# A change to a kernel

A Trainium2 kernel in Tile. Each change is traced through the code before it is run; then its result is given, and at the end why.

## The inputs

From the reference program:

~~~python
D_MODEL = 1024
BATCH = 1
SEQ = 256
DEPTH = 2
ATT_HEADS = 4
ATT_DIM = 64
ATT_QK = ATT_HEADS * 2 * ATT_DIM
ATT_WIDTH = ATT_HEADS * 2 * ATT_DIM
ROT_DIM = ATT_DIM // 4
ROPE_THETA = 500000.0
Q_BLOCK = 128
GDN_HEADS = 4
GDN_DK = 128
GDN_DV = 128
GDN_WIDTH = GDN_HEADS * GDN_DV
GDN_CONV_CH = 2 * GDN_HEADS * GDN_DK + GDN_WIDTH
CONV_K = 4
GDN_CHUNK = 64
IN_COLS = 2 * ATT_QK + ATT_WIDTH + GDN_CONV_CH + GDN_WIDTH + 2 * GDN_HEADS + 2 * D_MODEL
D_FF = 2816
N_EXPERTS = 8
TOP_K = 2
D_EXPERT = 3584
MOE_BLOCK = 256
NORM_EPS = 1e-6
MAX_POS_OFFSET = 4096
kernel_name = 'hybrid_diffattn_gdn_moe_block'
~~~

The reference program's inputs, by name, type and shape:

~~~text
x: float32 [1, 256, 1024]
positions: int32 [1, 256]
norm_mix_w: float32 [2, 1024]
w_in: float32 [2, 1024, 5640]
q_norm_w: float32 [2, 64]
k_norm_w: float32 [2, 64]
lam_vec: float32 [2, 4, 64]
subln_w: float32 [2, 128]
conv_w: float32 [2, 4, 1536]
a_log: float32 [2, 4]
dt_bias: float32 [2, 4]
gdn_norm_w: float32 [2, 128]
w_branch_a: float32 [2, 512, 1024]
w_branch_b: float32 [2, 512, 1024]
w_out: float32 [2, 1024, 1024]
norm_ffn_w: float32 [2, 1024]
ffn_w_gate_up: float32 [1, 1024, 5632]
ffn_w_down: float32 [1, 2816, 1024]
router_w: float32 [1, 1024, 8]
router_b: float32 [1, 8]
moe_w_gate_up: float32 [1, 8, 1024, 7168]
moe_w_down: float32 [1, 8, 3584, 1024]
~~~

## The kernel

This version passes the check below. Parts that the changes do not touch are left out, as marked.

~~~python
import math
from contextlib import ExitStack
import numpy as np
import concourse.bass as bass
import concourse.bacc as bacc
import concourse.tile as tile
from concourse import mybir
from concourse.bass_utils import run_bass_kernel_spmd
F32 = mybir.dt.float32
F32R = mybir.dt.float32r
I32 = mybir.dt.int32
AF = mybir.ActivationFunctionType
ALU = mybir.AluOpType
AX = mybir.AxisListType
P = 128
S = 256
NB = S // P
# ... lines 18 to 25 left out
UNIT = 2048
# ... lines 27 to 30 left out
N_EXP = 8
D_EXP = 3584
# ... lines 33 to 35 left out
LEVELS = (1, 2, 4, 8, 16)
K_TRI, K_IOTA, K_JLT, K_ROPE, K_TOK, K_KEPT = 0, 256, 384, 448, 456, 460
K_MUP, K_MLO, K_LEV = 0, 256, 512
K_POS = K_KEPT + K_LEV + 128 * len(LEVELS)
K_COLS = K_POS + 3 * N_EXP
# ... lines 41 to 65 left out
class Even:
    def __init__(self, pool, small):
        self.pool, self.small = pool, small
    def tile(self, shape, dtype, past=0, **kw):
        n = math.prod(shape[1:])
        if past:
            return self.pool.tile([shape[0], n + 128], dtype, **kw)[:, past:past + n].rearrange("p (a b) -> p a b", a=shape[1])
        return (self.small if n % 64 else self.pool).tile(shape, dtype, **kw)
def build(ctx, tc, nc, A, out, upto=99):
    whp = hp = None
    PSUM = bass.MemoryType.PSUM
    cp = Even(ctx.enter_context(tc.tile_pool(name="cp", bufs=1)), ctx.enter_context(tc.tile_pool(name="cs", bufs=1)))
    rawp = ctx.enter_context(tc.tile_pool(name="rawp", bufs=NRAW))
    cb = ctx.enter_context(tc.tile_pool(name="cb", bufs=1))
    V, T, G, SC = nc.vector, nc.tensor, nc.gpsimd, nc.scalar
# ... lines 81 to 85 left out
    K = cp.tile([P, K_KEPT], F32, name="K")
# ... lines 87 to 93 left out
        return pp.tile(shape, F32, tag="a", bufs=3, name=name)
    def psb(shape, name):
        return pp.tile(shape, F32, tag="b", bufs=3, name=name)
    def psc(shape, name, which=None):
# ... lines 98 to 100 left out
        return pp.tile(shape, F32, tag=f"c{which}", bufs=1, name=name)
# ... lines 102 to 119 left out
    def write(b, n):
        ns = slice(512 * n, 512 * (n + 1))
        nc.sync.dma_start(out[0, b * P:(b + 1) * P, ns], x[:, b, ns])
    pieces = [1]
    def split(raw_ap, shape, name):
        h = whp.tile(shape, F32R, tag="wh", name=f"wh_{name}")
        lo = whp.tile(shape, F32R, tag="wl", name=f"wl_{name}")
# ... lines 127 to 132 left out
    def block(tag, name, shape=(P, UNIT), dtype=F32):
        return cb.tile(list(shape), dtype, tag=tag, name=name)
    ring, nraw, halves = [None] * NRAW, [0], [2]
    def load(src):
# ... lines 137 to 139 left out
        if tag is None:
            raw = rawp.tile([P, UNIT], F32, tag="raw", name=name)
        else:
            raw = block(tag, name)
# ... lines 144 to 148 left out
    class Parts:
# ... lines 150 to 154 left out
        def __init__(self, pool, l):
            self.pool, self.turns = pool, {}
            self.blocks = {f"c{i}": block(f"c{i}", f"blk{l}{i}") for i in range(8)}
        def tile(self, shape, dtype, name, tag=None, **kw):
            tag = tag or name
            if tag not in self.PLACES:
                return self.pool.tile(shape, dtype, name=name, tag=tag, **kw)
            i = self.turns.get(tag, 0)
            self.turns[tag] = i + 1
            where, o = self.PLACES[tag][i % len(self.PLACES[tag])]
            v = self.blocks[where][0:shape[0], o:o + math.prod(shape[1:])]
            dims = "abcd"[:len(shape) - 1]
            return v.rearrange(f"p ({' '.join(dims)}) -> p {' '.join(dims)}", **dict(zip(dims, shape[1:])))
    def weight_cols(w, u0, nk, name):
        subs = []
        for u in range(nk // 4):
            raw = load(w[u0 + u]).rearrange("p (k n) -> p k n", k=4)
            for s in range(2):
                h, lo = split(raw[:, 2 * s:2 * s + 2, :], [P, 2, 512], f"{name}_{u}_{s}")
                subs.append((4 * u + 2 * s, h, lo))
        return subs
    def weight_rows(w, u, name):
        raw = load(w[u]).rearrange("p (k n) -> p k n", k=2)
        return [split(raw[:, s, :], [P, D], f"{name}_{s}") for s in range(2)]
    class Stream:
        def __init__(self, chunks):
            self.chunks = chunks
            self.units = [(c, u) for c in chunks for u in range(c["nk"] // 4)]
            self.raws, self.subs = [], []
# ... lines 184 to 187 left out
        def split_to(self, n):
            while len(self.subs) < min(n, 2 * len(self.units)):
# ... lines 190 to 192 left out
                raw = self.raws[i // 2][:, 2 * (i % 2):2 * (i % 2) + 2, :]
                self.subs.append(split(raw, [P, 2, 512], f"{c['name']}_{u}_{i % 2}"))
        def run(self, done, now):
            i = 0
            for c in self.chunks:
# ... lines 198 to 201 left out
                if c["held"]:
                    self.split_to(i + nk // 2)
                    for b in range(NB):
                        o = ps[b].rearrange("p a s -> p (a s)")
                        bs = slice(b * P, (b + 1) * P)
                        for k in range(nk):
                            wh, wl = (w[:, k % 2, :] for w in self.subs[i + k // 2])
# ... lines 209 to 213 left out
                for s in range(0 if c["held"] else nk // 2):
                    self.split_to(i + 3)
                    wh, wl = self.subs[i]
                    i += 1
                    for t in range(4):
                        if tok:
# ... lines 220 to 222 left out
                            first, last = k == 0, k == nk - 1
# ... lines 224 to 226 left out
                        else:
                            o = ps[t // 2][:, t % 2, :]
                            q = slice(t * P, (t + 1) * P)
                            for kk in range(2):
                                k = 2 * s + kk
                                first, last = k == 0, k == nk - 1
# ... lines 233 to 240 left out
        live = [[g(done, now), 0.0, None] for g in chains]
# ... lines 242 to 270 left out
    def wstat(subs, act, nt, ps, nk):
        ah, al = act
        for k0, wh, wl in subs:
            for t in range(nt):
                o = ps[t // 2][:, t % 2, :]
                cs_ = slice(t * P, (t + 1) * P)
                for kk in range(2):
                    k = k0 + kk
                    first, last = k == 0, k == nk - 1
# ... lines 280 to 284 left out
        V.tensor_scalar(a, src, scale, eps, op0=ALU.mult, op1=ALU.add)
# ... lines 286 to 291 left out
        G.tensor_tensor(y, a, m.to_broadcast(shape), op=ALU.pow)
        return y
    def norm_scale(pool, tag, bufs):
        ss = pool.tile([P, NB, 2], F32, name="nss")
        for n in range(2):
            ns = slice(512 * n, 512 * (n + 1))
# ... lines 298 to 319 left out
        for kp in range(KD // 2):
# ... lines 321 to 331 left out
        V.tensor_scalar(rc, r, math.sqrt(D), None, op0=ALU.mult)
# ... lines 333 to 369 left out
        c3 = float(np.float32(TWO_PI - c1 - c2))
        MAGIC = 12582912.0
        for i, (off, add) in enumerate(((0.25, math.pi / 2), (0.0, 0.0))):
# ... lines 373 to 384 left out
    def mixer(l, mp):
# ... lines 386 to 409 left out
        def conv(c, dst):
            def evict(ps):
                for i in range(2):
                    acc = mp.tile([P, 2, S], F32, tag="cv", bufs=2, name="cacc")
# ... lines 414 to 444 left out
            on = mp.tile([P, HEADS, P], F32, name="on", **tmp)
# ... lines 446 to 452 left out
        def gdn_pre(done, now):
# ... lines 454 to 482 left out
            eq = mp.tile([P, NB, HEADS], F32, name="eq")
# ... lines 484 to 530 left out
        def solve(b):
            def chain(done, now):
# ... lines 533 to 541 left out
                V.tensor_tensor(Sb, idb, Nb, op=ALU.subtract)
                V.transpose(Tb.rearrange("p h c -> p (h c)"), Sb.rearrange("p h c -> p (h c)"))
                for i in range(1, len(LEVELS)):
# ... lines 545 to 549 left out
                    X = mp.tile([P, HEADS, P], F32, tag=f"X{b}", name="X")
                    SC.copy(X, pX)
                    yield 0.85, 1.3
                    pT = psb([P, HEADS, P], "pT")
                    for h in range(HEADS):
                        mm(pT[:, h, :], Si[:, b, h, :], X[:, h, :], True, True)
                    V.tensor_tensor(Tb, Tb, pT, op=ALU.subtract)
# ... lines 557 to 559 left out
                X = mp.tile([P, HEADS, P], F32, tag=f"X{b}", name="X")
                pT = psb([P, HEADS, 32], "pT")
                pairs = [(slice(q, q + 32), slice(q + 32, q + 64)) for q in (0, 64)]
                for a, c in pairs:
                    for h in range(HEADS):
                        mm(pX[c, h, :], src[a, h, c], Ti[a, b, h, a], True, True)
                    SC.copy(X[c, :, 0:32], pX[c])
                yield 0.43, 1.3
                for a, c in pairs:
                    for h in range(HEADS):
                        mm(pT[c, h, :], Si[c, b, h, c], X[c, h, 0:32], True, True)
# ... lines 571 to 573 left out
                top, low = slice(0, 64), slice(64, P)
# ... lines 575 to 577 left out
                X = mp.tile([P, HEADS, P], F32, tag=f"X{b}", name="X")
                SC.copy(X[low, :, top], pX[low])
                yield 0.43, 1.3
                pS = psb([P, HEADS, 64], "pS")
                for h in range(HEADS):
                    mm(pS[top, h, :], X[low, h, top], Si[low, b, h, low], True, True)
# ... lines 584 to 587 left out
        def gdn_qk(done, now):
# ... lines 589 to 599 left out
            done["A"] = now[0] + 1.5
        def gdn_post(done, now):
            yield "cv"
            for b in range(NB):
# ... lines 604 to 606 left out
                V.tensor_tensor(vm[:, b, :, :], pv, sk[:, b, :, None].to_broadcast([P, HEADS, P]), op=ALU.mult)
# ... lines 608 to 614 left out
            V.tensor_tensor(vn[:, 0, :, :], U1, beta[:, 0, :, None].to_broadcast([P, HEADS, P]), op=ALU.mult)
# ... lines 616 to 620 left out
            V.tensor_tensor(R, vm[:, 1, :, :], pR, op=ALU.subtract)
            yield 0.85, 1.3
            yield "A"
# ... lines 624 to 632 left out
            V.tensor_tensor(vn[:, 1, :, :], pU2, beta[:, 1, :, None].to_broadcast([P, HEADS, P]), op=ALU.mult)
# ... lines 634 to 644 left out
            for b, turn in enumerate((turn0, turn1)):
                pt_ = turn()
                bs = slice(b * P, (b + 1) * P)
# ... lines 648 to 650 left out
                V.tensor_tensor(obl[:, :, bs], u, obh[:, :, bs], op=ALU.subtract)
# ... lines 652 to 656 left out
        def qk_evict(m):
            def evict(ps):
                rs = mp.tile([P, NB, 8], F32, tag="rs", bufs=2, name="rs")
                for b in range(NB):
# ... lines 661 to 664 left out
                    V.tensor_reduce(rs[:, b, :], sq, axis=AX.X, op=ALU.add)
                rq, _ = rsqrt(mp, rs, [P, NB, 8], 1.0 / 64, EPS, "q")
                for b in range(NB):
                    t = qt[b][:, m, :, :]
                    V.tensor_tensor(t, t, rq[:, b, :, None].to_broadcast([P, 8, 64]), op=ALU.mult)
                    G.tensor_tensor(t, t, qkw[:, l, m, None, :].to_broadcast([P, 8, 64]), op=ALU.mult)
# ... lines 671 to 674 left out
        def attention(done, now):
            yield "ak"
            for b in range(NB):
                q16 = qt[b].rearrange("p m g d -> p (m g) d")
                x1, x2 = q16[:, :, 0:8], q16[:, :, 8:16]
                c_ = cs[:, 0, b, None, :].to_broadcast([P, 16, 8])
                s_ = cs[:, 1, b, None, :].to_broadcast([P, 16, 8])
# ... lines 682 to 687 left out
                V.tensor_tensor(x1, rc, rb_, op=ALU.subtract)
# ... lines 689 to 699 left out
            def scores(h):
                pr_ = mp.tile([P, 2, S + P], F32, tag="pr_", bufs=2, name="pr_")
                st = mp.tile([P, 2, 2, NB], F32, tag="st", bufs=3, name="st")
                for m in range(2):
                    ms = slice(64 * m, 64 * m + 64)
# ... lines 705 to 709 left out
                V.tensor_reduce(st[:, 0, :, 0], pr_[:, :, 0:P], axis=AX.X, op=ALU.max)
                V.tensor_reduce(st[:, 0, :, 1], pr_[:, :, P:P + S], axis=AX.X, op=ALU.max)
                V.tensor_scalar(st[:, 0], st[:, 0], -0.125, None, op0=ALU.mult)
                for m in range(2):
                    for b in range(NB):
                        q = slice(0, P) if b == 0 else slice(P, P + S)
                        SC.activation(pr_[:, m, q], pr_[:, m, q], AF.Exp, bias=st[:, 0, m, b:b + 1], scale=0.125,
                                      accum_out=st[:, 1, m, b:b + 1])
                V.reciprocal(st[:, 1], st[:, 1])
                V.tensor_scalar(st[:, 1, 1, :], st[:, 1, 1, :], nlam[:, l:l + 1], None, op0=ALU.mult)
                for b in range(NB):
                    q = slice(0, P) if b == 0 else slice(P, P + S)
# ... lines 722 to 746 left out
            for b in range(NB):
                for h in range(HEADS):
                    hs = slice(h * P, (h + 1) * P)
# ... lines 750 to 756 left out
            for b in range(NB):
                pt_ = turns[b]()
                bs = slice(b * P, (b + 1) * P)
                SC.activation(oa[:, 0, :, bs], pt_, AF.Copy, scale=subw[:, l:l + 1])
                V.scalar_tensor_tensor(oa[:, 1, :, bs], pt_, subw[:, l:l + 1], oa[:, 0, :, bs], op0=ALU.mult, op1=ALU.subtract)
                yield 0.8, 1.5 * (1 - b)
            done["oa"] = now[0] + 1.6
        def z_evict(ps):
            for i in range(2):
                q = slice(2 * i, 2 * i + 2)
# ... lines 767 to 772 left out
        def gate_evict(g, c):
            def evict(ps):
                tag, bufs = ((("t4", 2), ("kT", 1)), (("t4", 2), ("qT", 1)))[g][c]
                t = sg[g, c] = mp.tile([P, HEADS, S], F32, tag=tag, bufs=bufs, name=f"sg{g}{c}")
                for i in range(2):
                    q = slice(2 * i, 2 * i + 2)
# ... lines 779 to 782 left out
        def yb_evict(c):
            def evict(ps):
                t = sg[1, c]
                for i in range(2):
                    q = slice(2 * i, 2 * i + 2)
                    V.scalar_tensor_tensor(t[:, q, :], t[:, q, :], 1.0, ps[i], op0=ALU.add, op1=ALU.mult)
            return evict
        def ya_evict(c):
            def evict(ps):
# ... lines 792 to 795 left out
                for i in range(2):
                    q = slice(2 * i, 2 * i + 2)
                    q2 = slice(4 * c + 2 * i, 4 * c + 2 * i + 2)
# ... lines 799 to 801 left out
                    V.scalar_tensor_tensor(ml[:, q2, :], ga[:, q, :], 0.5, mh[:, q2, :], op0=ALU.mult, op1=ALU.subtract)
# ... lines 803 to 809 left out
        def chunk(name, w, u0, nk, a, tok, evict, lat, need=None, held=False):
            return dict(name=name, w=w, u0=u0, nk=nk, act=a, tok=tok, evict=evict, lat=lat, need=need, held=held)
        class Late:
            def __init__(self, d, *keys):
                self.d, self.keys = d, keys
# ... lines 815 to 817 left out
        wa, wb, wo = A["w_branch_a"][l], A["w_branch_b"][l], A["w_out"][l]
        stream = Stream([
# ... lines 820 to 828 left out
            chunk("ga1", wi, U_GA + 2, KD, act, False, gate_evict(0, 1), 2.0, "A"),
            chunk("gb1", wi, U_GB + 2, KD, act, False, gate_evict(1, 1), 2.0, "A"),
# ... lines 831 to 835 left out
            chunk("wo1", wo, 2, KD, Late(mg, "h", "l"), True, out_evict(1), 0.0, held=True),
        ])
        stream.load_to(3)
        M = mp.tile([P, K_POS - K_KEPT], F32, name="M")
        if l == 0:
            late_constants()
        nc.sync.dma_start(M, A["consts"][:, K_KEPT:K_POS])
# ... lines 843 to 846 left out
    def ffn(l, fp):
        wg, wd = A["ffn_w_gate_up"], A["ffn_w_down"]
# ... lines 849 to 858 left out
        def down(c, ah, al):
            w2 = weight_rows(wd, c, f"fd{c}")
            steps = [(s, n, b) for s in range(2) for n in range(2) for b in range(NB)]
            if 2 * c + 1 == nff - 1:
                steps.sort(key=lambda t: t[1:])
            for s, n, b in steps:
                wh, wl = w2[s]
                first, last = c + s == 0, 2 * c + s == nff - 1
                bs, ns = slice(b * P, (b + 1) * P), slice(512 * n, 512 * (n + 1))
                mm(po[b][n], ah[:, s, bs], wh[:, ns], first, False)
                mm(po[b][n], ah[:, s, bs], wl[:, ns], False, False)
                mm(po[b][n], al[:, s, bs], wh[:, ns], False, last)
        pend = None
        for c in range(nff // 2):
            pg, pu = [bank(f"pf{i}") for i in range(2)]
            wstat(weight_cols(wg, 2 * c, KD, f"fg{c}"), act, 4, [pg, pu], KD)
            gt = fp.tile([P, 2, S], F32, tag="gt", bufs=2, name="gt")
            up = fp.tile([P, 2, S], F32, tag="up", bufs=2, name="up")
            V.tensor_tensor(gt, pg, rB, op=ALU.mult)
            SC.activation(gt, gt, AF.Silu)
            V.tensor_tensor(up, pu, rB, op=ALU.mult)
            V.tensor_tensor(gt, gt, up, op=ALU.mult)
            ah = fp.tile([P, 2, S], F32R, tag="ah", bufs=3, name="ah")
            al = fp.tile([P, 2, S], F32R, tag="al", bufs=3, name="al")
            SC.copy(ah, gt)
            V.tensor_tensor(al, gt, ah, op=ALU.subtract)
            if pend:
                down(*pend)
            pend = (c, ah, al)
        down(*pend)
        with tc.high_priority():
            for n in range(2):
                for b in range(NB):
                    xs = x[:, b, 512 * n:512 * (n + 1)]
                    V.tensor_tensor(xs, xs, po[b][n], op=ALU.add)
    def moe(l, ep, wp, dram):
        NS, E = P, N_EXP
        nch = D_EXP // 512
# ... lines 897 to 911 stand in the diff
                        pin(SC.copy(h, raw))
                    self.raws.append(raw)
                    self.his.append(h)
            def lo(self, n):
                while len(self.los) < min(n, len(self.srcs)):
                    i = len(self.los)
                    self.hi(i + 1)
                    raw, h = self.raws[i], self.his[i]
                    if i % 3 == 0:
# ... lines 921 to 927 stand in the diff
                self.lo(i + 3)
                return self.his[i], self.los[i]
        who = ep.tile([P, E], I32, name="who")
        number = [0] + [None] * (E - 1)
        def source(name, q, u):
            if number[q] is None:
                number[q] = nc.values_load(who[0:1, q:q + 1], engines=[mybir.EngineType.SP], min_val=0, max_val=E - 1)
            return A[name][number[q], u]
        def sources(order):
            srcs, prev = [], []
            for q, c in order:
                srcs += [("moe_w_gate_up", q, u + i) for u in (2 * c, 14 + 2 * c) for i in range(2)] + prev
                prev = [("moe_w_down", q, 2 * c + i) for i in range(2)]
# ... lines 941 to 948 stand in the diff
            V.tensor_scalar(wn, wn, math.sqrt(D), None, op0=ALU.mult)
            rw = ep.tile([P, KD, E], F32, name="rw")
# ... lines 951 to 969 stand in the diff
            slot = ep.tile([P, NB, E], F32, name="slot")
            def scores(b, n):
                ns = slice(512 * n, 512 * (n + 1))
                ps = psb([P, 4, P], "pnt")
                for i in range(4):
                    T.transpose(ps[:, i, :], x[:, b, (4 * n + i) * P:(4 * n + i + 1) * P], ident)
                SC.copy(hT[:, 4 * n:4 * n + 4, b * P:(b + 1) * P], ps)
                sq = ep.tile([P, 512], F32, tag="eah", bufs=1, name="nsq")
                SC.activation(sq, x[:, b, ns], AF.Square, accum_out=ss[:, b, n:n + 1])
                for k in range(4 * n, 4 * n + 4):
                    mm(pl[b], hT[:, k, b * P:(b + 1) * P], rw[:, k, :], k == 0, k == KD - 1)
            def choose(b):
                c = slice(b, b + 1)
                V.scalar_tensor_tensor(a[:, c], ss[:, b, 0:1], D * EPS, ss[:, b, 1:2], op0=ALU.add, op1=ALU.add)
                G.tensor_tensor(r[:, c], a[:, c], mhalf, op=ALU.pow)
                V.scalar_tensor_tensor(lg[:, b, :], pl[b], r[:, c], rb, op0=ALU.mult, op1=ALU.add)
                lj, le = lg[:, b, None, :].to_broadcast([P, E, E]), lg[:, b, :, None].to_broadcast([P, E, E])
                V.tensor_tensor(eq[:, b], lj, le, op=ALU.is_equal)
                V.tensor_tensor(gt[:, b], lj, le, op=ALU.is_gt)
                V.tensor_tensor(eq[:, b], eq[:, b], jlt, op=ALU.mult)
                V.tensor_tensor(gt[:, b], gt[:, b], eq[:, b], op=ALU.add)
                V.tensor_reduce(rank[:, b, :], gt[:, b], axis=AX.X, op=ALU.add)
                V.tensor_scalar(sel[:, b, :], rank[:, b, :], 1.5, None, op0=ALU.is_lt)
                pc = psa([P, E], "pc")
# ... lines 994 to 997 left out
                V.tensor_tensor(slot[:, b, :], sel[:, b, :], pc, op=ALU.mult)
                for n in range(2):
                    ns = slice(512 * n, 512 * (n + 1))
                    SC.activation(xs[b][:, ns], xs[b][:, ns], AF.Copy, scale=r[:, c])
            def weigh(b, n):
                ns = slice(512 * n, 512 * (n + 1))
                (G, V)[n].tensor_tensor(xs[b][:, ns], x[:, b, ns], wn[:, ns], op=ALU.mult)
            for b in range(NB):
                scores(b, 0)
                weigh(b, 0)
            for b in range(NB):
                scores(b, 1)
                weigh(b, 1)
# ... lines 1011 to 1018 stand in the diff
            G.tensor_copy(iota2[:, HALF * i:HALF * (i + 1)], iota[:, 0:HALF])
        G.tensor_tensor(halves2, ident[:, 0:HALF], ident[:, HALF:P], op=ALU.add)
        held = ep.tile([P, NB, E, 3], F32, name="held")
        xd = dram.tile([S, D], F32, name="xd")
# ... lines 1023 to 1072 stand in the diff
                sl = ep.tile([P, NB, E], F32, name="slot2")
                for b in range(NB):
                    V.tensor_tensor(sl[:, b, :], slotp[:, b, :], kp[:, 8:16], op=ALU.subtract)
                xt = [ep.tile([P, D], F32, tag=("xs0", "hTf")[b], name=f"xt{b}") for b in range(NB)]
                for b in range(NB):
                    nc.sync.dma_start(xt[b], xd[b * P:(b + 1) * P, :])
            order = [v for q in range(E) for v in one(q)] if off else pairs
            ws = Weights(sources(order), "o") if off else W
            used = [0]
            def gather(e):
                GM = ep.tile([P, NB, NS], F32, tag="GM", bufs=2, name="GM")
                early, half = not off and e == 0, not off and few(e)
                for b in range(NB):
                    place = slot0[:, b, :] if early else sl[:, b, e:e + 1]
                    V.tensor_tensor(GM[:, b], iota0 if early else iota2 if half else iota, place.to_broadcast([P, NS]), op=ALU.is_equal)
                xg = rows = None
                if not off and e:
                    ph = psb([P, 3], "pheld")
                    for b in range(NB):
                        mm(ph, GM[:, b], held[:, b, e, :], b == 0, b == NB - 1)
# ... lines 1093 to 1096 left out
                    empty = K[:, K_TOK + 2:K_TOK + 3]
                    V.tensor_tensor(rows[:, 1:2], rows[:, 1:2], empty, op=ALU.mult)
                    V.tensor_tensor(rows[:, 0:1], rows[:, 0:1], rows[:, 1:2], op=ALU.subtract)
# ... lines 1100 to 1102 left out
                    G.indirect_dma_start(out=xg[0:n, :], out_offset=None, in_=xd[:, :],
                                         in_offset=bass.IndirectOffsetOnAxis(ap=ri[0:n, 0:1], axis=0))
                    rows = (ri, rows)
                def turn():
                    n = HALF if half else P
                    hs = ep.tile([P, KD, 2, n], F32R, tag="hTf" if half else "hTe", bufs=1 if half else 2, name="hTe")
                    for kq in range(0, KD, 4):
# ... lines 1110 to 1117 left out
                        pin(SC.copy(hs[:, kq:kq + 4, 0, :], pg_))
                        pin(V.tensor_tensor(hs[:, kq:kq + 4, 1, :], pg_, hs[:, kq:kq + 4, 0, :], op=ALU.subtract))
                    return hs, GM, rows
                return turn
            def unit(k):
                used[0] += 1
                return [w.rearrange("p (k n) -> p k n", k=k) for w in ws.take(used[0] - 1)]
            def mp(o, lhsT, rhs, start, stop):
                pin(T.matmul(o, lhsT, rhs, start=start, stop=stop))
            def products(o, parts, wh, wl, first, last):
                if len(parts) == 1:
                    mp(o, parts[0], wh, first, False)
                    mp(o, parts[0], wl, False, last)
                else:
                    mp(o, parts[0], wh, first, False)
                    mp(o, parts[0], wl, False, False)
                    mp(o, parts[1], wh, False, last)
            def gu(hTe, half, name):
                ps = psa([P, 512], f"p{name}")
                for u in range(2):
                    wh, wl = unit(4)
                    for kk in range(4):
                        k = 4 * u + kk
                        parts = [hTe[:, k].rearrange("p a s -> p (a s)")] if half else [hTe[:, k, 0, :], hTe[:, k, 1, :]]
# ... lines 1142 to 1157 stand in the diff
                for n in range(2):
                    pin(SC.activation(ys[:, 512 * n:512 * (n + 1)], py[n], AF.Copy, scale=w[:, 2:3]))
                n = HALF if half else P
                for r in range(0, P, n):
                    G.indirect_dma_start(out=acc[:, :], out_offset=bass.IndirectOffsetOnAxis(ap=ri[0:n, 1:2], axis=0),
                                         in_=ys[r:r + n, :], in_offset=None, compute_op=ALU.add)
            def turned_one_hot(GMe):
                pgt = psb([P, S], "pgt")
                for b in range(NB):
                    pin(T.transpose(pgt[:, b * P:(b + 1) * P], GMe[:, b, :], ident))
                GT = ep.tile([P, S], F32R, tag="GT", bufs=1, name="GT")
                pin(V.tensor_copy(GT, pgt))
                return GT
# ... lines 1171 to 1178 stand in the diff
                        pso = psb([P, 512], "pso")
                        mm(pso, GT[:, b * P:(b + 1) * P], yh, True, False)
                        mm(pso, GT[:, b * P:(b + 1) * P], yl, False, True)
                        V.scalar_tensor_tensor(x[:, b, ns], pso, gate[:, b, e:e + 1], x[:, b, ns],
                                               op0=ALU.mult, op1=ALU.add)
                        if e == E - 1:
# ... lines 1185 to 1196 stand in the diff
                down(e, c, act, st["py"])
                if c == nch - 1:
                    if st["rows"]:
                        add_rows(st["rows"], st["half"], st["py"])
                    else:
                        scatter(e, st["GT"], st["py"])
                    if not off and e == 0:
                        for b in range(NB):
                            nc.scalar.dma_start(acc[b * P:(b + 1) * P, :], x[:, b, :])
                    if not off and e == E - 2:
                        for b in range(NB):
                            nc.gpsimd.dma_start(x[:, b, :], acc[b * P:(b + 1) * P, :])
            states, turns = {}, {}
            for v, (e, c) in enumerate(order):
                if c == 0:
                    hTe, GMe, rows = have.pop(e)
                    half = not off and few(e)
                    if off or e in (0, E - 1):
# ... lines 1215 to 1220 stand in the diff
                g = ep.tile([P, 512], F32, tag="egt", bufs=1, name="egt")
                pin(SC.activation(g, pg_, AF.Copy if st["half"] else AF.Silu))
                pu_ = gu(st["hTe"], st["half"], f"u{e}")
                if st["half"]:
                    up = ep.tile([P, 512], F32, tag="eup", bufs=1, name="eup")
                    pin(SC.copy(up, pu_))
                else:
                    pin(V.tensor_tensor(g, pu_, g, op=ALU.mult))
                todo = {} if not off else {1: ("get", e + 1), 4: ("turn", e + 1)}
                if not off:
                    if e == 0:
                        todo = {1: ("get", 1), 3: ("turn", 1), 4: ("get", 2), 6: ("turn", 2)}
                    elif st["half"]:
                        todo = {1: ("get", e + 1), 3: ("turn", e + 1), 4: ("get", e + 2), 6: ("turn", e + 2)}
                what, q = todo.get(c, (None, E))
                if q < E and what == "get":
                    turns[q] = gather(q)
                elif q < E:
# ... lines 1239 to 1241 left out
                if st["half"]:
                    pt_ = psb([P, 2, 4, HALF], "pef")
                    for i, r in enumerate((g, up)):
                        for t in range(4):
                            pin(T.matmul(pt_[:, i, t, :], r[:, t * P:(t + 1) * P], halves2, start=i + t == 0, stop=i + t == 4))
                    sg = ep.tile([P, 4, HALF], F32, tag="GT", bufs=1, name="esg")
                    pin(SC.activation(sg, pt_[:, 0], AF.Silu))
                    pin(V.tensor_tensor(sg, pt_[:, 1], sg, op=ALU.mult))
                    a2 = ep.tile([P, 4, 2, HALF], F32R, tag="ea2", bufs=1, name="ea2")
                    def parts(a2=a2, sg=sg):
                        pin(SC.copy(a2[:, :, 0, :], sg))
                        pin(V.tensor_tensor(a2[:, :, 1, :], sg, a2[:, :, 0, :], op=ALU.subtract))
                    later.append(parts)
                    act = [a2.rearrange("p t a s -> p t (a s)")]
                else:
                    pt_ = psb([P, 4, NS], "pet")
                    for t in range(4):
                        pin(T.transpose(pt_[:, t, :], g[:, t * P:(t + 1) * P], ident))
                    act = [ep.tile([P, 4, NS], F32R, tag=t, bufs=1, name=t) for t in ("eah", "eal")]
                    pin(SC.copy(act[0], pt_))
                    pin(V.tensor_tensor(act[1], pt_, act[0], op=ALU.subtract))
                if c == 0:
                    if st["half"]:
                        st["py"] = [psa([P, 512], "pya"), psb([P, 512], "pyb")]
                    else:
                        st["py"] = [psc([P, 512], f"py{n}", n) for n in range(2)]
                pend.append((st, e, c, act))
                if c == nch - 3 and not st["rows"]:
                    st["GT"] = turned_one_hot(st["GM"])
            finish()
        experts(0)
        most = nc.values_load(cint[0:1, 0:1], min_val=0, max_val=S)
        with tc.If(most > NS):
            experts(NS)
    with ExitStack() as early:
        hp = Even(early.enter_context(tc.tile_pool(name="hp", bufs=1)), None)
        whp = early.enter_context(tc.tile_pool(name="whp", bufs=4))
# ... lines 1279 to 1282 left out
        if upto >= 1:
            with tc.tile_pool(name="mp0", bufs=1) as mp, tc.tile_pool(name="ms0", bufs=1) as ms:
                pieces[0] = 2
                mixer(0, Parts(beside(mp, ms), 0))
        if upto >= 2:
            with tc.tile_pool(name="fp0", bufs=1) as fp, tc.tile_pool(name="fs0", bufs=1) as fs:
                pieces[0] = 1
                ffn(0, Even(fp, fs))
        if upto >= 3:
            with tc.tile_pool(name="mp1", bufs=1) as mp, tc.tile_pool(name="ms1", bufs=1) as ms:
                pieces[0] = 2
                mixer(1, Parts(beside(mp, ms), 1))
    if upto >= 4:
        with tc.tile_pool(name="wp", bufs=1) as wp, tc.tile_pool(name="over", bufs=1) as over, tc.tile_pool(name="ep", bufs=1) as ep, \
                tc.tile_pool(name="es", bufs=1) as es, \
                tc.tile_pool(name="dram", bufs=1, space=bass.MemoryType.DRAM) as dram:
            ring[:] = ["c3", "c1", "c2", "c0", "c4", "c5", "c6"] + [None] * NRAW
            nraw[0] = 0
            over.tile([P, 384], F32, name="over")
            moe(1, Even(ep, es), wp, dram)
# ... lines 1303 to 1306 left out
def program(arrays, upto=99):
    nc = bacc.Bacc("TRN2", target_bir_lowering=False, num_devices=1)
    A = {k: nc.dram_tensor(k, a.shape, mybir.dt.from_np(a.dtype), kind="ExternalInput").ap() for k, a in arrays.items()}
    out = nc.dram_tensor("out", (1, S, D), F32, kind="ExternalOutput").ap()
    with tile.TileContext(nc, schedule_with_timeline_sim=True) as tc, ExitStack() as ctx:
        build(ctx, tc, nc, A, out, upto)
    return nc
def host_arrays(inputs):
    f = {k: np.asarray(v) for k, v in inputs.items()}
    def col_units(w):
        k, n = w.shape
        t = w.reshape(k // 512, 4, P, n // 512, 512).transpose(3, 0, 2, 1, 4)
        return t.reshape(-1, P, UNIT)
    def row_units(w):
        return w.reshape(-1, 2, P, D).transpose(0, 2, 1, 3).reshape(-1, P, UNIT)
    def small(w):
        return w.reshape(KD, P, 8).transpose(1, 0, 2).reshape(P, KD * 8)
    def stack(ws):
        return np.ascontiguousarray(np.stack(ws))
    a = {"x": np.ascontiguousarray(f["x"]), "consts": shape_constants(), "ident": np.eye(P, dtype=np.float32)}
    w_in = f["w_in"]
    a["w_in"] = stack([col_units(np.concatenate([w[:, :C_BETA], w[:, C_GA:]], axis=1)) for w in w_in])
# ... lines 1329 to 1349 left out
~~~

## The check

Each version is built for the chip and then run in the instruction-level simulator with its race detector on. The run must end, and the outputs must be finite and agree with the reference within bounds. A version can fail by a data race, a semaphore race, a deadlock, NaN or inf, wrong values, a read of memory that it has not written, or a refusal by the build. The simulator fills memory that was never written with NaN and refuses most reads of bytes that still belong to an earlier tile. Tile gives a tile its slot at its first write; tiles of one tag take their slots in the order in which the code first writes them, while other ready work may be reordered; a deadlock over slots is found when the kernel is built. The race detector takes semaphore waits and drains, with what follows from them, as order. Queue order serves between TensorE's matmuls and transposes, except in the row-tile case below; on another engine it does not order a compute instruction's write after an earlier compute instruction's read, whatever the distance. It also counts as data races, when nothing orders them, two engines on one PSUM bank and 32-partition quadrant, reads included; two matmuls from different row tiles of one tiling mode into one bank and quadrant; and two Pool instructions in which different Q7 cores both read or both write the same 16 partitions, the cores being counted from each operand's start partition. A wait on an engine's compute instruction covers its earlier compute instructions. Most reads of SBUF or PSUM bytes last written under another tensor's name are refused, padding included.

## Change 1, to the kernel above

~~~diff
--- before.py
+++ after.py
@@ -897,15 +897,15 @@
         def pin(ins):
             return tc.keep_in_program_order(ins)
         class Weights:
-            def __init__(self, srcs, name):
-                self.srcs, self.name = srcs, name
+            def __init__(self, srcs, name, ahead=False):
+                self.srcs, self.name, self.ahead = srcs, name, ahead
                 self.raws, self.his, self.los = [], [], []
-            def hi(self, n, first=None):
+            def hi(self, n):
                 while len(self.his) < min(n, len(self.srcs)):
                     i = len(self.his)
                     raw = load(source(*self.srcs[i]))
-                    if first:
-                        h = block(first, f"wh_{self.name}{i}", dtype=F32R)
+                    if self.ahead and i == 0:
+                        h = block("c6", f"wh_{self.name}{i}", dtype=F32R)
                         SC.copy(h, raw)
                     else:
                         h = wp.tile([P, UNIT], F32R, tag="wh", bufs=4, name=f"wh_{self.name}{i}")
@@ -921,7 +921,9 @@
                         w = block("c7", f"wl_{self.name}{i}", dtype=F32R)
                     else:
                         w = wp.tile([P, UNIT], F32R, tag="wl", bufs=2, name=f"wl_{self.name}{i}")
-                    pin(V.tensor_tensor(w, raw, h, op=ALU.subtract))
+                    ins = V.tensor_tensor(w, raw, h, op=ALU.subtract)
+                    if i or not self.ahead:
+                        pin(ins)
                     self.los.append(w)
             def take(self, i):
                 self.hi(i + 4)
@@ -941,8 +943,8 @@
             return srcs + prev
         one = lambda q: [(q, c) for c in range(nch)]
         pairs = one(0) + [(q + i, c) for q in range(1, E - 1, 2) for c in range(nch) for i in range(2)] + one(E - 1)
-        W = Weights(sources(pairs), "e")
-        W.hi(1, "c6")
+        W = Weights(sources(pairs), "e", True)
+        W.lo(1)
         with tc.high_priority():
             wn = ep.tile([P, D], F32, tag="hTe", bufs=2, name="wn")
             nc.scalar.dma_start(wn, A["norm_moe"].partition_broadcast(P))
@@ -951,19 +953,21 @@
             nc.scalar.dma_start(rw, A["router_w"].rearrange("p (k n) -> p k n", k=KD))
             wc = cols[:, V_FFN + 8 * l:V_FFN + 8 * l + 8]
             V.scalar_tensor_tensor(rw, rw, math.sqrt(D), wc[:, :, None].to_broadcast([P, KD, E]), op0=ALU.mult, op1=ALU.mult)
+            kp = ep.tile([P, 3 * E], F32, name="kp")
+            nc.scalar.dma_start(kp, A["consts"][:, K_POS:K_COLS])
             hT = ep.tile([P, KD, S], F32, tag="hTe", bufs=2, name="hTr")
             xs = [ep.tile([P, D], F32, tag=("xs0", "hTf")[b], name=f"xs{b}") for b in range(NB)]
             pl = [psc([P, E], f"pl{b}", b) for b in range(NB)]
             ss = ep.tile([P, NB, 2], F32, name="nss")
             a = ep.tile([P, NB], F32, name="nra")
             r = ep.tile([P, NB], F32, name="nr")
-            work = wp.tile([P, UNIT], F32, tag="wl", bufs=2, name="work")
+            work = ep.tile([P, 512], F32, tag="eup", name="work")
             gt, eq = (work[:, i * NB * E * E:(i + 1) * NB * E * E].rearrange("p (b e j) -> p b e j", b=NB, e=E) for i in range(2))
             rank, lg, ex = (work[:, 2 * NB * E * E + i * NB * E:2 * NB * E * E + (i + 1) * NB * E].rearrange("p (b e) -> p b e", b=NB)
                             for i in range(3))
             sel = ep.tile([P, NB, E], F32, name="sel")
             slot0 = ep.tile([P, NB, 1], F32, name="slot0")
-            iota0 = ep.tile([P, P], F32, tag="GT", name="iota0")
+            iota0 = work[:, 384:512]
             iota = K[:, K_IOTA:K_IOTA + P]
             G.tensor_copy(iota0, iota)
             jlt = K[:, K_JLT:K_JLT + 64].rearrange("p (e j) -> p e j", e=E)
@@ -1011,8 +1015,6 @@
                 choose(b)
         gate = ep.tile([P, NB, E], F32, name="gate")
         slotp = ep.tile([P, NB, E], F32, name="slotp")
-        kp = ep.tile([P, 3 * E], F32, name="kp")
-        nc.scalar.dma_start(kp, A["consts"][:, K_POS:K_COLS])
         iota2 = ep.tile([P, P], F32, name="iota2")
         halves2 = ep.tile([P, HALF], F32, name="halves2")
         for i in range(2):
@@ -1023,50 +1025,49 @@
         acc = dram.tile([S + P, D], F32, name="acc")
         for b in range(NB):
             nc.scalar.dma_start(xd[b * P:(b + 1) * P, :], xs[b])
-        nc.scalar.dma_start(acc[S:S + P, :], x[:, 0, :])
         cint = ep.tile([P, 1], I32, name="cint")
         def gates():
             pcn = psb([P, E], "pcn")
             for b in range(NB):
                 mm(pcn, ones, sel[:, b, :], b == 0, b == NB - 1)
             cnt = ep.tile([P, 2, E], F32, name="cnt")
-            V.tensor_copy(cnt[:, 0], pcn)
-            V.tensor_copy(cnt[:, 1], cnt[:, 0])
-            V.tensor_scalar(cnt[:, 1, 0:1], cnt[:, 0, 0:1], float(S + 1), None, op0=ALU.add)
+            pin(V.tensor_copy(cnt[:, 0], pcn))
+            pin(V.tensor_copy(cnt[:, 1], cnt[:, 0]))
+            pin(V.tensor_scalar(cnt[:, 1, 0:1], cnt[:, 0, 0:1], float(S + 1), None, op0=ALU.add))
             cj, ce = cnt[:, 1, None, :].to_broadcast([P, E, E]), cnt[:, 1, :, None].to_broadcast([P, E, E])
-            V.tensor_tensor(eq[:, 0], cj, ce, op=ALU.is_equal)
-            V.tensor_tensor(gt[:, 0], cj, ce, op=ALU.is_gt)
-            V.tensor_tensor(eq[:, 0], eq[:, 0], jlt, op=ALU.mult)
-            V.tensor_tensor(gt[:, 0], gt[:, 0], eq[:, 0], op=ALU.add)
-            V.tensor_reduce(cnt[:, 1], gt[:, 0], axis=AX.X, op=ALU.add)
+            pin(V.tensor_tensor(eq[:, 0], cj, ce, op=ALU.is_equal))
+            pin(V.tensor_tensor(gt[:, 0], cj, ce, op=ALU.is_gt))
+            pin(V.tensor_tensor(eq[:, 0], eq[:, 0], jlt, op=ALU.mult))
+            pin(V.tensor_tensor(gt[:, 0], gt[:, 0], eq[:, 0], op=ALU.add))
+            pin(V.tensor_reduce(cnt[:, 1], gt[:, 0], axis=AX.X, op=ALU.add))
             at = ep.tile([P, E, E], F32, name="at")
             ranks, most_, numbers = (kp[:, 8 * i:8 * i + 8] for i in range(3))
-            V.tensor_tensor(at, cnt[:, 1, None, :].to_broadcast([P, E, E]), ranks[:, :, None].to_broadcast([P, E, E]), op=ALU.is_equal)
+            pin(V.tensor_tensor(at, cnt[:, 1, None, :].to_broadcast([P, E, E]), ranks[:, :, None].to_broadcast([P, E, E]), op=ALU.is_equal))
             def placed(out, v):
-                V.tensor_tensor(gt[:, 0], at, v[:, None, :].to_broadcast([P, E, E]), op=ALU.mult)
-                V.tensor_reduce(out, gt[:, 0], axis=AX.X, op=ALU.add)
-            placed(cnt[:, 1], numbers)
-            V.tensor_copy(who, cnt[:, 1])
-            placed(cnt[:, 1], cnt[:, 0])
-            V.tensor_tensor(cnt[:, 1], cnt[:, 1], most_, op=ALU.subtract)
+                n = v.shape[1]
+                pin(V.tensor_tensor(gt[:, 0:n], at[:, None].to_broadcast([P, n, E, E]), v[:, :, None, :].to_broadcast([P, n, E, E]), op=ALU.mult))
+                pin(V.tensor_reduce(out, gt[:, 0:n], axis=AX.X, op=ALU.add))
+            placed(cnt[:, 1:2], numbers[:, None])
+            pin(V.tensor_copy(who, cnt[:, 1]))
+            placed(cnt[:, 1:2], cnt[:, 0:1])
+            pin(V.tensor_tensor(cnt[:, 1], cnt[:, 1], most_, op=ALU.subtract))
             cmax = ep.tile([P, 1], F32, name="cmax")
-            V.tensor_reduce(cmax, cnt[:, 1], axis=AX.X, op=ALU.max)
-            V.tensor_scalar(cmax, cmax, float(P), None, op0=ALU.add)
-            V.tensor_copy(cint, cmax)
+            pin(V.tensor_reduce(cmax, cnt[:, 1], axis=AX.X, op=ALU.max))
+            pin(V.tensor_scalar(cmax, cmax, float(P), None, op0=ALU.add))
+            pin(V.tensor_copy(cint, cmax))
             mx = ep.tile([P, NB], F32, name="mx")
-            V.tensor_reduce(mx, lg, axis=AX.X, op=ALU.max)
-            V.tensor_tensor(ex, lg, mx[:, :, None].to_broadcast([P, NB, E]), op=ALU.subtract)
-            SC.activation(ex, ex, AF.Exp)
-            V.scalar_tensor_tensor(ex, slot, 0.0, ex, op0=ALU.is_gt, op1=ALU.mult)
-            V.tensor_reduce(mx, ex, axis=AX.X, op=ALU.add)
-            V.reciprocal(mx, mx)
-            V.tensor_tensor(ex, ex, mx[:, :, None].to_broadcast([P, NB, E]), op=ALU.mult)
-            for b in range(NB):
-                placed(gate[:, b, :], ex[:, b, :])
-                placed(slotp[:, b, :], slot[:, b, :])
-            V.tensor_copy(held[:, :, :, 0], K[:, K_TOK:K_TOK + 2, None].to_broadcast([P, NB, E]))
-            V.memset(held[:, :, :, 1], 1.0)
-            V.tensor_copy(held[:, :, :, 2], gate)
+            pin(V.tensor_reduce(mx, lg, axis=AX.X, op=ALU.max))
+            pin(V.tensor_tensor(ex, lg, mx[:, :, None].to_broadcast([P, NB, E]), op=ALU.subtract))
+            pin(SC.activation(ex, ex, AF.Exp))
+            pin(V.scalar_tensor_tensor(ex, slot, 0.0, ex, op0=ALU.is_gt, op1=ALU.mult))
+            pin(V.tensor_reduce(mx, ex, axis=AX.X, op=ALU.add))
+            pin(V.reciprocal(mx, mx))
+            pin(V.tensor_tensor(ex, ex, mx[:, :, None].to_broadcast([P, NB, E]), op=ALU.mult))
+            placed(gate, ex)
+            placed(slotp, slot)
+            pin(V.tensor_copy(held[:, :, :, 0], K[:, K_TOK:K_TOK + 2, None].to_broadcast([P, NB, E])))
+            pin(V.memset(held[:, :, :, 1], 1.0))
+            pin(V.tensor_copy(held[:, :, :, 2], gate))
         def experts(off):
             sl, xt = slotp, xs
             if off:
@@ -1142,16 +1143,17 @@
                         products(ps, parts, wh[:, kk, :], wl[:, kk, :], k == 0, k == KD - 1)
                 return ps
             def down(e, c, act, py):
-                for t2 in range(0, 4, 2):
-                    f0 = 4 * c + t2
-                    order = [(s, n) for s in range(2) for n in range(2)]
-                    if e == E - 1 and f0 + 2 == D_EXP // P:
-                        order.sort(key=lambda t: t[1])
-                    wh, wl = unit(2)
-                    for s, n in order:
-                        first, last = f0 + s == 0, f0 + s == D_EXP // P - 1
-                        ns = slice(512 * n, 512 * (n + 1))
-                        products(py[n], [a[:, t2 + s, :] for a in act], wh[:, s, ns], wl[:, s, ns], first, last)
+                steps = [(i, r, n) for i in range(2) for r in range(2) for n in range(2)]
+                if e == E - 1 and c == nch - 1:
+                    steps.sort(key=lambda t: t[2])
+                ws2 = {}
+                for i, r, n in steps:
+                    if i not in ws2:
+                        ws2[i] = unit(2)
+                    wh, wl = ws2[i]
+                    f = 4 * c + 2 * i + r
+                    ns = slice(512 * n, 512 * (n + 1))
+                    products(py[n], [a[:, 2 * i + r, :] for a in act], wh[:, r, ns], wl[:, r, ns], f == 0, f == D_EXP // P - 1)
             def add_rows(rows, half, py):
                 ri, w = rows
                 ys = ep.tile([P, D], F32, tag="xs0", name="ys")
@@ -1171,8 +1173,8 @@
             def scatter(e, GT, py):
                 for n in range(2):
                     ns = slice(512 * n, 512 * (n + 1))
-                    yh = ep.tile([P, 512], F32R, tag="eah", bufs=1, name="yh")
-                    yl = ep.tile([P, 512], F32R, tag="eal", bufs=1, name="yl")
+                    yh = ep.tile([P, 512], F32R, tag=("egt", "eah")[n], name="yh")
+                    yl = ep.tile([P, 512], F32R, tag=("eup", "eal")[n], name="yl")
                     SC.copy(yh, py[n])
                     V.tensor_tensor(yl, py[n], yh, op=ALU.subtract)
                     for b in range(NB):
@@ -1185,12 +1187,12 @@
                             write(b, n)
             with tc.high_priority():
                 have = gather(0)
-            ws.hi(2)
-            ws.lo(1)
+            ws.hi(1 if off else 4)
+            ws.lo(1 if off else 2)
             with tc.high_priority():
                 have = {0: have()}
             if not off:
-                gates()
+                pin(nc.scalar.dma_start(acc[S:S + P, :], x[:, 0, :]))
             pend, later = [], []
             def finish():
                 st, e, c, act = pend.pop()
@@ -1215,6 +1217,8 @@
                         rows = None
                     states[e] = dict(hTe=hTe, GM=GMe, rows=rows, half=half)
                 st = states[e]
+                if not off and v == 1:
+                    gates()
                 pg_ = gu(st["hTe"], st["half"], f"g{e}")
                 while later:
                     later.pop()()
~~~

### Trace

1. The diff, in order.
   - `Weights`: new flag `ahead`. Unit 0's high part goes to block `c6`, and unit 0's subtract is not pinned.
   - `W.hi(1, "c6")` becomes `W.lo(1)`, so block `c7` is written early.
   - `kp` and its load move up.
   - `work` leaves `wp` tag `wl` for `ep` tag `eup` at [P,512]. `iota0` leaves tag `GT` for `work[:, 384:512]`.
   - The `acc[S:S+P]` DMA moves down and is pinned.
   - `gates` is pinned, and `placed` takes a block dimension.
   - `down` has one step list per chunk.
   - `scatter`: for n=0, `yh` has tag `egt` and `yl` has tag `eup`; for n=1, `eah` and `eal`.
   - `ws.hi`/`ws.lo` counts change, and `gates()` runs at `v == 1`.

2. Unit 0. `lo(1)` calls `hi(1)`. The load fills ring entry `c3`, `block("c6", ...)` gets `SC.copy(h, raw)`, and since 0 % 3 == 0 the low part goes to `block("c7", ...)`. `c6` comes back as a raw tag at ring index 6. Does that raw tile wait for something later in the code? `wh_e0` is read in the first `gu`, at take(0), and take(0) needs only `hi(4)`. Raw 6 is loaded at take(3) or before it, with unit 0 taken already, so this closes.

3. `work` columns. `gt` and `eq` hold 128 each (0 to 255); `rank`, `lg` and `ex` hold 16 each (256 to 303). `iota0` is 384 to 511. Nothing overlaps, and the total of 512 fits. The first write is `G.tensor_copy(iota0, iota)`. The next `eup` tile in the code is either `up` of a half expert or `yl` of expert 0's scatter, both far past `v == 1`, where `gates` reads `work` last. Closed.

4. `placed` shapes. `numbers[:, None]` is [P,1,8], so n=1, and `gt[:, 0:1]` is [P,1,8,8]. For `ex` and `slot`, n=2: `v[:, :, None, :]` is [P,2,1,8] broadcast to [P,2,8,8], which is three free dims. The Trainium skill gives `tensor_tensor` three 3-D patterns, the partition being carried apart by a start address and a channel count, so this is legal. The reduce over X gives [P,2,8], which is the shape of `gate` and `slotp`. `gt` at n=2 covers columns 0 to 127 and leaves `ex` alone.

5. `gates` at `v == 1`: does anything read its outputs sooner? `gather(0)` uses `slot0` and `iota0` (`early`). `gather(1)` comes through `todo` at c=1, after `gates()` in the same trip. `who` is read for q=1 at source index 4 + 6*6 = 40. At v=0, takes 0 to 3 reach `hi(7)` at most, so `who` is written first. `held` is read for e>0 only. Closed.

6. `acc`. The pad rows are written before `accumulate` rows reach them, and `x[:, 0, :]` is read before expert 0's scatter in code order. Both are tiles whose accesses are tracked, so the DMA is waited for.

7. `down`. For i=0, (r,n) runs (0,0),(0,1),(1,0),(1,1), then i=1. f = 4c + 2i + r matches the old `f0 + s`. With the last chunk sorted by n, both units are taken at n=0 and kept through n=1. Two units with both parts live at once is within `wh` bufs=4. For the low parts, `wl` has 2 slots plus `c7`, which is three in rotation. Take of the second unit asks `lo(i+3)`, i being that unit. For last units the count stops at `len(self.srcs)`, so nothing further is wanted. Closed.

8. `scatter` tags. The question is who holds `egt` when `scatter(0, ...)` is traced. `scatter` is called by `finish()`, which pops the previous chunk. Within a trip the printed code is: `pg_ = gu(...)`, `while later`, `g = ep.tile([P, 512], F32, tag="egt", bufs=1, ...)`, `pin(SC.activation(g, ...))`, `pu_`, the `todo` branch, three lines left out, and then the reads of `g`. `pend.append` stands at the end of the trip. No printed line in the trip calls `finish`, so its per-trip call falls in the left-out three lines, after the `elif q < E:` body and ahead of the reads of `g`. The call after the loop alone would leave six of seven chunks unprocessed.

9. Run v=7, which is (e=1, c=0). Expert 0's chunk 6 is pending and `st["rows"]` is None. `g` of v=7 already occupies the single `egt` slot, written by the activation. `finish()` traces `down`, then `scatter(0, ...)`. n=0: `yh = ep.tile(..., tag="egt")` on a pool of bufs=1. Its first write, `SC.copy(yh, py[0])`, waits until `g` is released. `g` is released by its last readers: `T.matmul(pt_[:, i, t, :], r[...], halves2, ...)` if expert 1 is half, or `T.transpose(pt_[:, t, :], g[...], ident)` if not. If half, `up` holds `eup` too, so `yl` waits on the same readers.

10. Could those readers go ahead of the scatter? `SC.copy(yh)`, the subtract and `mm(pso, ...)` are not pinned, so engine order alone leaves room. The readers write `pt_ = psb([P, 2, 4, HALF], "pef")` or `psb([P, 4, NS], "pet")`, tag `b`. `pso = psb([P, 512], "pso")` has tag `b` as well and stands earlier in the code. Tiles of one tag are first written in code order, so `pef`/`pet` cannot be first written before `pso`, and `pso` is first written by a matmul reading `yh`. The chain: `yh` waits for `g`'s release, that waits for the write of `pef`/`pet`, that for `pso`, and that for `yh`. Three slots of `b` do not help, since order and not count holds it.

11. Does the old code meet this? `yh` was in `eah` and `yl` in `eal`. The previous chunk's `act` had been read by `down`, and the current `act` is allocated after `finish()`, so the slots came free. The new n=1 tags keep that. The new n=0 tags do not. In `experts(NS)` the same stands at each expert's end.

12. Weighing. Weights, `gates`, `placed`, `down` and `acc` close. The `egt` cycle does not depend on data or timing: it follows from the slot order at the first chunk after expert 0. Only the exact placing of `finish()` rests on unprinted lines, and the printed ones leave it one place. The forecast is a slot deadlock found at the build.

Verdict before the run: it deadlocks (chance of passing: 14 in 100).

### Result

The version deadlocked.

~~~text
DeadlockException: Deadlock detected!
Tile GM_10255 (needed by I-10256, InstTensorTensor from kernel.py::1088) is waiting for a slot of tag 'GM' (without tag= or offset=, a tile's tag is its name) of pool 'ep' (bufs=2); all of that tag's slots are held by GM_8563, GM_9276.
Tile yh_8235 (needed by I-8237, InstTensorCopy from kernel.py::1178) is waiting for a slot of tag 'egt' of pool 'ep' (bufs=1); all of that tag's slots are held by egt_8149.
Tile raw61_8478 (needed by I-8479, InstDMACopy from kernel.py::146) is waiting for a slot of tag 'c3' of pool 'cb' (bufs=1); all of that tag's slots are held by raw49_8217.
If the tiles on a line above must be live at the same time, raise bufs= for their tag or give some of them another tag.
  line 1351, in kernel: nc = program(arrays)
  line 1315, in program: with tile.TileContext(nc, schedule_with_timeline_sim=True) as tc, ExitStack() as ctx:
~~~

## Trying a fix

Steps 8 to 10 found this fault: yh_8235 is expert 0's n=0 `yh`, refused the one `egt` slot that egt_8149, expert 1's first `g`, holds. A repair must keep early experts off `egt` and `eup`; only the last expert's scatter, after the loop, can use them.

~~~diff
--- before.py
+++ after.py
@@ -1174,6 +1174,6 @@
                 for n in range(2):
                     ns = slice(512 * n, 512 * (n + 1))
-                    yh = ep.tile([P, 512], F32R, tag=("egt", "eah")[n], name="yh")
-                    yl = ep.tile([P, 512], F32R, tag=("eup", "eal")[n], name="yl")
+                    yh = ep.tile([P, 512], F32R, tag=("egt", "eah")[n if e == E - 1 else 1], name="yh")
+                    yl = ep.tile([P, 512], F32R, tag=("eup", "eal")[n if e == E - 1 else 1], name="yl")
                     SC.copy(yh, py[n])
                     V.tensor_tensor(yl, py[n], yh, op=ALU.subtract)
~~~

Earlier experts return to `eah` and `eal`, whose readers in `down` stand before the scatter. Expert 7's scatter comes from the last `finish()`, when the final `g` has had its readers traced, so `egt` and `eup` can be released. No slot or byte is added. The remaining risk is a race or a wrong value that the build failure hid, in the moved `gates` or the early weights; neither shows in the printed lines. Chance of passing: 82 in 100.

The patched version passed the check.

The run confirms, in the simulator and not on a chip, that the circle is gone. The patch cures the fault but gives up the separate `n` buffers in every scatter except the last of each pass. The try's "must keep early experts off `egt` and `eup`" is too strong: more `egt` and `eup` slots could also serve, and in `experts(NS)` `half` is false, so no `up` holds `eup`. The try's "expert 1's first `g`" rests on the place of the `finish()` call, which is in the left-out lines.

## Why change 1 failed

A tile's single slot comes free only after all its traced accessors, and tiles of one tag are first written in code order. A pending chunk's scatter therefore cannot borrow the single slot of a tile that the current chunk has written, where that tile's last reads must come after the scatter. Here they must, because they write `pef` or `pet`, which follow the scatter's `pso` in tag `b`. The message's `GM` and `raw61` lines name later tiles; the patch leaves their tags and slots alone and the build goes through. Before the change, `eah` and `eal` protected these lines: their earlier readers are in `down`, and the current chunk's `act` comes later.

On a chip. The build stops while the instructions are being ordered, so no program exists and nothing reaches a chip.

The trace in hindsight. Steps 8 to 10 decided it: `g` holding `egt`, then tag `b` order. Step 11 is false in "In `experts(NS)` the same stands at each expert's end": after the last expert no later `g` exists, so it stands at every expert's end but the last, and the patched version uses that one. Step 8's "six of seven chunks" is miscounted: `order` has 8 experts of 7 chunks and `finish()` pops one, so a call after the loop alone would leave 55 of 56; its conclusion stands. Steps 8 and 9 placed `finish()` by inference over left-out lines; the message's `egt_8149` before `yh_8235` supports it. The pass settles the doubts closed in steps 2 to 7 for the simulator only, as those lines are unchanged.

To carry over. When a tile moves to another tag, check which tiles hold its slots at the point of the call and whether their last readers can run without the moved tile, above all in a software-pipelined loop where a pending chunk's work is traced between the write and the last read of the current chunk's tile.
